# A change to a kernel

A Trainium2 kernel in raw Bass. Each change is traced through the code before it is run; then its result is given, and at the end why.

## The inputs

From the reference program:

~~~python
D_MODEL = 1024
BATCH = 1
SEQ = 256
DEPTH = 2
N_BRANCH = 4
MIX_W = 256
SGU_GROUPS = 4
SGU_CHUNK = 128
N_Q_HEADS = 4
N_KV_HEADS = 2
HEAD_DIM = 64
WINDOW = 128
ROT_DIM = HEAD_DIM // 4
ROPE_THETA = 500000.0
SHORT_CONV = 3
CONFORMER_CONV = 31
N_GROUPS = 4
EXPERTS_PER_GROUP = 4
N_EXPERTS = N_GROUPS * EXPERTS_PER_GROUP
TOP_K = 2
D_EXPERT = 256
EPS = 1e-6
IN_WIDTHS = (MIX_W, MIX_W,
             N_Q_HEADS * HEAD_DIM, N_KV_HEADS * HEAD_DIM, N_KV_HEADS * HEAD_DIM,
             MIX_W, MIX_W, MIX_W,
             MIX_W, MIX_W)
D_IN = sum(IN_WIDTHS)
kernel_name = 'hybrid_gated_branches_hier_moe'
_drawn_inputs = setup_inputs
def setup_inputs(seed: int = 0) -> dict:
    key = jax.random.key(seed)
    ks = jax.random.split(key, 32)
    L = DEPTH
    f32 = jnp.float32
    def nrm(k, shape, scale):
        return jax.random.normal(k, shape, dtype=f32) * scale
    def gain(k, shape):
        return 1.0 + nrm(k, shape, 0.02)
    return {
        'x': nrm(ks[0], (BATCH, SEQ, D_MODEL), 1.0),
        'positions': jnp.broadcast_to(jnp.arange(SEQ, dtype=jnp.int32)[None], (BATCH, SEQ)),
        'norm1_g': gain(ks[1], (L, D_MODEL)),
        'w_in': nrm(ks[2], (L, D_MODEL, D_IN), D_MODEL ** -0.5),
        'sgu_ln_g': gain(ks[3], (L, MIX_W)),
        'sgu_ln_b': nrm(ks[4], (L, MIX_W), 0.02),
        'sgu_w': nrm(ks[5], (L, SGU_GROUPS, SGU_CHUNK, SGU_CHUNK), SGU_CHUNK ** -0.5),
        'sgu_b': gain(ks[6], (L, SGU_GROUPS, SGU_CHUNK)),
        'q_norm_g': gain(ks[7], (L, HEAD_DIM)),
        'k_norm_g': gain(ks[8], (L, HEAD_DIM)),
        'sinks': nrm(ks[9], (L, N_Q_HEADS), 0.5),
        'conv3_w': nrm(ks[10], (L, SHORT_CONV, MIX_W), SHORT_CONV ** -0.5),
        'conv31_w': nrm(ks[11], (L, CONFORMER_CONV, MIX_W), CONFORMER_CONV ** -0.5),
        'conv31_b': nrm(ks[12], (L, MIX_W), 0.02),
        'cnorm_g': gain(ks[13], (L, MIX_W)),
        'cnorm_b': nrm(ks[14], (L, MIX_W), 0.02),
        'w_branch': nrm(ks[15], (L, N_BRANCH, MIX_W, D_MODEL), MIX_W ** -0.5),
        'w_gate': nrm(ks[16], (L, D_MODEL, N_BRANCH * D_MODEL), D_MODEL ** -0.5),
        'b_gate': nrm(ks[17], (L, N_BRANCH * D_MODEL), 0.02),
        'w_o': nrm(ks[18], (L, D_MODEL, D_MODEL), D_MODEL ** -0.5),
        'norm2_g': gain(ks[19], (L, D_MODEL)),
        'w_group': nrm(ks[20], (L, D_MODEL, N_GROUPS), D_MODEL ** -0.5),
        'b_group': nrm(ks[21], (L, N_GROUPS), 0.01),
        'w_expert': nrm(ks[22], (L, D_MODEL, N_EXPERTS), D_MODEL ** -0.5),
        'b_expert': nrm(ks[23], (L, N_EXPERTS), 0.01),
        'w_e_gate': nrm(ks[24], (L, N_EXPERTS, D_MODEL, D_EXPERT), D_MODEL ** -0.5),
        'w_e_up': nrm(ks[25], (L, N_EXPERTS, D_MODEL, D_EXPERT), D_MODEL ** -0.5),
        'w_e_down': nrm(ks[26], (L, N_EXPERTS, D_EXPERT, D_MODEL), D_EXPERT ** -0.5),
    }
def setup_inputs(seed=0):
    import zlib
    import numpy as np
    out = dict(_drawn_inputs(seed))
    spreads = {}
    factors = {'sgu_ln_g': 20.708,
     'sgu_ln_b': 13.836,
     'q_norm_g': 4.017,
     'k_norm_g': 6.623,
     'sinks': 69.518,
     'cnorm_g': 12.097,
     'cnorm_b': 12.986,
     'b_gate': 3.25,
     'b_group': 90.123,
     'b_expert': 20.924,
     'sgu_b': 5.951,
     'norm2_g': 3.518}
    for name, (base, spread) in spreads.items():
        noise = np.random.default_rng([zlib.crc32(name.encode()), seed]).standard_normal(out[name].shape)
        drawn = base * np.exp(spread * noise) if base else spread * noise
        out[name] = __import__('jax').numpy.asarray(drawn.astype(out[name].dtype))
    for name, factor in factors.items():
        out[name] = (out[name] * factor).astype(out[name].dtype)
    return out
~~~

## The kernel

This version passes the check below. Parts that the changes do not touch are left out, as marked.

~~~python
from contextlib import ExitStack
import numpy as np
import concourse.bass as bass
from concourse import mybir
F32 = mybir.dt.float32
F32R = mybir.dt.float32r
I32 = mybir.dt.int32
ALU = mybir.AluOpType
ACT = mybir.ActivationFunctionType
AX = mybir.AxisListType.X
P = 128
EPS = 1e-6
ROPE_THETA = 500000.0
NEG = -1.0e30
RAW = 4
PART = 4
UNIT = 2048
DMAS = 2
def trunk(nc, x_in, positions, norm1_g, w_in, sgu_ln_g, sgu_ln_b, sgu_w, sgu_b, q_norm_g, k_norm_g, sinks,
          conv3_w, conv31_w, conv31_b, cnorm_g, cnorm_b, w_branch, w_gate, b_gate, w_o,
          norm2_g, w_group, b_group, w_expert, b_expert, w_e_gate, w_e_up, w_e_down, out):
    DEPTH, D, D_IN = w_in.shape
    SEQ = x_in.shape[1]
    T = SEQ // P
    KT = D // P
    NBR, MIX = w_branch.shape[1], w_branch.shape[2]
    CT = MIX // P
    GS = sgu_w.shape[1]
    HD = q_norm_g.shape[1]
    NQ = sinks.shape[1]
    NKV = (D_IN - 7 * MIX - NQ * HD) // (2 * HD)
    NH = NQ + NKV
    ROT = HD // 4
    HALF = ROT // 2
    K3, K31 = conv3_w.shape[1], conv31_w.shape[1]
    NG = w_group.shape[2]
    NE = w_expert.shape[2]
    EPG = NE // NG
    F = w_e_gate.shape[3]
    FT = F // P
    NR = NG + NE
# ... lines 42 to 48 left out
    NA, NM = len(units_a), len(units_m)
    assert all(n % r == 0 for n in (NA, NM) for r in (RAW, PART))
    G0, Y0, O0 = 10, 26, 30
    AHEAD = PART - 1
    def width(n, moe):
        kind, _, h = ("gu", 0, 0) if moe else units_a[n]
        return UNIT // 2 if kind == "in_last" or (kind == "out" and h == 1) else UNIT
    class At:
        def __init__(self, l, passes, moe):
            self.l, self.passes, self.moe = l, passes, moe
        def unit(self, n):
            return (self.l + 1) * NA + self.passes * NM + n if self.moe else self.l * NA + self.passes * NM + n
        def ring(self, n):
            return self.unit(n) + 1
        def slot(self, n, ring):
            return n % ring
        def landed(self, n):
            layers = self.l + 1 if self.moe else self.l
            return 16 * DMAS * (layers * (NA // RAW) + self.passes * (NM // RAW) + n // RAW + 1)
    with ExitStack() as ctx:
        def sb(name, shape, dt=F32):
            return ctx.enter_context(nc.sbuf_tensor(name, shape, dt))
        def sem(name):
            return ctx.enter_context(nc.semaphore(name))
# ... lines 73 to 101 left out
        NROW = K31 + 3 + K3
# ... lines 103 to 134 left out
        def take(n):
            at_small[0] += n
            return small[:, at_small[0] - n:at_small[0]]
        r1 = take(24 * T).rearrange("p (i t) -> p i t", t=T)
        r4 = take(12 * T * NG).rearrange("p (i t g) -> p i t g", t=T, g=NG)
        lg = take(T * NR).rearrange("p (t r) -> p t r", t=T)
        cmf = take(T * 8).rearrange("p (t m) -> p t m", t=T)
        cwf = take(NG * 16).rearrange("p (g m) -> p g m", g=NG)
        cwt = take(2 * NG * EPG).rearrange("p (q e) -> p q e", e=EPG)
        cnt = take(4 * NG).rearrange("p (i g) -> p i g", g=NG)
        pr = take(T * NE).rearrange("p (t g e) -> p t g e", t=T, g=NG)
        cmr = sb("cmr", [P, T, 16], F32R)
        tab_f = sb("tab_f", [P, 3, 8])
        tab = sb("tab", [P, 3, 8], I32)
# ... lines 149 to 180 left out
        def merged_part(h, q):
            return h[:, 4 * (q % 2):4 * (q % 2) + 4, P * (q // 2):P * (q // 2) + P]
        bank = [ctx.enter_context(nc.psum_tensor(f"bank{i}", [P, 512], F32)) for i in range(8)]
        landed = [sem(f"landed{i}") for i in range(RAW)]
        hi_done = sem("hi_done")
        split_done = sem("split_done")
# ... lines 187 to 194 left out
        def S(name):
            if name not in names:
                names[name] = sem(name)
            return names[name]
        DVE_STEPS = 157
        class Steps:
            def __init__(self, eng, s):
                self.eng, self.s, self.n = eng, s, 0
                self.base = 0
            def at(self, base):
                self.base, self.n = base, 0
            def do(self, ins):
                ins.then_inc(self.s, 1)
                self.n += 1
                self.eng.wait_ge(self.s, self.base + self.n)
            def mark(self, ins):
                ins.then_inc(self.s, 1)
                self.n += 1
                return self.n
            def upto(self, n):
                self.eng.wait_ge(self.s, self.base + n)
        block = ctx.enter_context(nc.Block())
        @block.sync
        def _(sp):
# ... lines 219 to 222 left out
            def norm_gains(l):
                sp.dma_start(g1[:, :], norm1_g[l].rearrange("(p c) -> p c", c=KT)).then_inc(par_g, 16)
# ... lines 225 to 240 left out
            def row(w, l):
                return w[l].unsqueeze(0).to_broadcast([P, w.shape[1]])
            def router_parameters(l):
                sp.dma_start(wr[:, :, 0:NG], w_group[l].rearrange("(p c) e -> p c e", c=KT)).then_inc(par_r, 16)
                sp.dma_start(wr[:, :, NG:NR], w_expert[l].rearrange("(p c) e -> p c e", c=KT)).then_inc(par_r, 16)
                sp.dma_start(rb[0:NG, :], b_group[l].unsqueeze(1)).then_inc(par_r, 16)
                sp.dma_start(rb[NG:NR, :], b_expert[l].unsqueeze(1)).then_inc(par_r, 16)
                sp.dma_start(g2[:, :], norm2_g[l].rearrange("(p c) -> p c", c=KT)).then_inc(par_r, 16)
# ... lines 249 to 285 left out
            def first_units(at, l):
                for n in range(AHEAD):
                    load(at, n, *units_a[n], l)
# ... lines 289 to 293 left out
            with sp.Fori(0, DEPTH) as l:
                before = sp.value_load(tab[0:1, 0, 7:8], min_val=0, max_val=DEPTH * (NG + 1))
                at = At(l, before, False)
                for n in range(AHEAD, NA):
                    load(at, n, *units_a[n], l)
                with sp.Fori(0, NG - 1) as g:
                    at = At(l, before + g, True)
                    for n, (kind, i, h) in enumerate(units_m):
                        load(at, n, kind, i, h, l, g * EPG + i, table=n == NM - 1)
                npass = sp.value_load(tab[0:1, 0, 6:7], min_val=NG, max_val=NG + 1)
                with sp.Fori(NG - 1, npass) as p:
                    g = sp.value_load(tab[0:1, 0, bass.ds(p, 1)], min_val=0, max_val=NG - 1)
                    at = At(l, before + p, True)
                    for n, (kind, i, h) in enumerate(units_m):
                        load(at, n, kind, i, h, l, g * EPG + i)
                nxt = (l + 1) % DEPTH
                first_units(At(l + 1, before + npass, False), nxt)
                sp.wait_ge(S("x_mid"), 4 * (l + 1))
                norm_gains(nxt)
                mixer_parameters(nxt)
                sp.wait_ge(S("gp_hi"), 2 * (before + l) + 2)
                router_parameters(nxt)
            for t in range(T):
# ... lines 317 to 325 left out
            def step(ins):
                ins.then_inc(pool_consts, 1)
                k[0] += 1
                pool.wait_ge(pool_consts, k[0])
# ... lines 330 to 367 left out
            def power(ready, dst, src, width, done, l):
                pool.wait_ge(S(ready), l + 1)
                g.tensor_tensor(dst, src, mhalf[:, 0:width], ALU.pow).then_inc(S(done), 1)
# ... lines 371 to 386 left out
        def _(act):
            a = nc.scalar
            def hi(at, n):
                slot = at.slot(n, RAW)
                act.wait_ge(landed[slot], at.landed(n))
                act.wait_ge(unit_used, at.ring(n))
                w = width(n, at.moe)
                a.activation(w_hi[:, at.slot(n, PART), 0:w], raw[:, slot, 0:w], ACT.Copy).then_inc(hi_done, 1)
            def used(at, n):
                act.wait_ge(unit_used, at.unit(n) + PART + 1)
            def pass_tokens(half, slot):
                a.activation(g_hi[:, 4 * half:4 * half + 4, :], xg[:, 4 * half:4 * half + 4, bass.ds(slot, P)],
                             ACT.Copy).then_inc(S("gp_hi"), 1)
            def scale_rows(l, n, t):
                act.wait_ge(S(n + "_rs"), l + 1)
                a.activation(xn[:, t, :, :], x[:, t, :].rearrange("q (p c) -> q c p", c=KT), ACT.Identity,
                             scale=rstd[:, t:t + 1]).then_inc(S(n + "_xa"), 1)
            act.wait_ge(S("angles"), 1)
            a.activation(cos_sin[:, :, :, :], rope[:, 0, 0:2, 0:2, :], ACT.Sin).then_inc(S("rope_ready"), 1)
            def square(t):
                a.activation(xn[:, t, :, :].rearrange("p k s -> p (k s)"), x[:, t, :], ACT.Square,
                             accum_out=ssq[:, t:t + 1]).then_inc(S("n1_ssq"), 1)
# ... lines 409 to 416 left out
            with act.Fori(0, DEPTH) as l:
                before = act.value_load(tab[0:1, 0, 7:8], min_val=0, max_val=DEPTH * (NG + 1))
                at = At(l, before, False)
                act.wait_ge(par_g, 16 * (l + 1))
                for k in range(KT):
# ... lines 422 to 424 left out
                act.wait_ge(par_a, 16 * 14 * (l + 1))
                a.activation(bg_hi[:, :], bg_raw[:, :], ACT.Copy).then_inc(S("bg_hi_done"), 1)
                for n in range(AHEAD, 6):
                    hi(at, n)
# ... lines 429 to 437 left out
                for t in range(T):
                    a.activation(qkv[:, t, :], bank[2 + t][:, :], ACT.Copy).then_inc(S("win_act"), 1)
                hi(at, 8)
                hi(at, 9)
                hi(at, 10)
                used(at, 5)
                a.activation(c_b[:, :, :].rearrange("p c s -> p (c s)"), bank[0][:, :], ACT.Copy).then_inc(S("win_act"), 1)
                a.activation(c_gate[:, :, :].rearrange("p c s -> p (c s)"), bank[1][:, :],
                             ACT.Copy).then_inc(S("win_act"), 1)
                hi(at, 11)
                hi(at, 12)
# ... lines 449 to 452 left out
                def gate(b):
                    used(at, G0 + 2 * b + 1)
                    for t in range(T):
                        if b == 6 and t == 0:
                            act.wait_ge(S("o_done"), l + 1)
                        a.activation(gates[:, b, t, :], bank[(2 * b + t + 1) % 4][:, :],
                                     ACT.Sigmoid).then_inc(S("gates_done"), 1)
                hi(at, 14)
                for t in range(T):
                    act.wait_ge(S("qk_tp"), T * l + t + 1)
                    a.activation(qk_t[:, t, :], bank[6 + t][:, 0:384], ACT.Copy).then_inc(S("qk_t_done"), 1)
                hi(at, 15)
                gate(0)
# ... lines 466 to 481 left out
                for i, b in enumerate((7, 4, 5)):
                    act.wait_ge(S("p_tp"), 3 * l + i + 1)
                    a.activation(p_t[:, 4 * i:4 * i + 4, :].rearrange("p a s -> p (a s)"), bank[b][:, :],
                                 ACT.Copy).then_inc(S("p_t_done"), 1)
                hi(at, 22)
                act.wait_ge(S("ya_done"), l + 1)
                a.activation(y_hi[:, 0, :], u_t[:, :], ACT.Copy).then_inc(S("y_hi_done"), 1)
                act.wait_ge(S("yc_done"), l + 1)
                a.activation(y_hi[:, 2, :], yc_out, ACT.Copy).then_inc(S("y_hi_done"), 1)
                hi(at, 23)
                gate(4)
                act.wait_ge(S("o_done"), l + 1)
                a.activation(y_hi[:, 1, :], bank[6][:, :], ACT.Copy).then_inc(S("y_hi_done"), 1)
                hi(at, 24)
                hi(at, 25)
                gate(5)
                hi(at, 26)
                act.wait_ge(S("dc_done"), l + 1)
                a.activation(d_sig[:, :, :].rearrange("p c s -> p (c s)"), d_acc[:, :, :].rearrange("p c s -> p (c s)"),
                             ACT.Square).then_inc(S("dsq_done"), 1)
                hi(at, 27)
                gate(6)
                hi(at, 28)
                gate(7)
                hi(at, 29)
                act.wait_ge(S("dv_done"), l + 1)
                a.activation(dn[1], dn[0], ACT.Ln).then_inc(S("dln_done"), 1)
                act.wait_ge(S("dln_done"), l + 1)
                a.activation(dn[1], dn[1], ACT.Exp, scale=-0.5).then_inc(S("dr0_done"), 1)
                act.wait_ge(S("dx_done"), l + 1)
                for c in range(CT):
                    a.activation(d_sig[:, c, :], d_acc[:, c, :], ACT.Silu, bias=cols[:, c, K31 + 2:K31 + 3],
                                 scale=cols[:, c, K31 + 1:K31 + 2]).then_inc(S("yd_done"), 1)
                act.wait_ge(S("yd_done"), CT * (l + 1))
                a.activation(y_hi[:, 3, :], d_sig[:, :, :].rearrange("p c s -> p (c s)"), ACT.Copy).then_inc(S("y_hi_done"), 1)
                for n in range(30, 33):
                    hi(at, n)
                for q in range(4):
                    act.wait_ge(S("m_tp"), 4 * l + q + 1)
                    a.activation(merged_part(h_hi, q), bank[q][:, :].rearrange("p (k s) -> p k s", k=4),
                                 ACT.Copy).then_inc(S("m_hi_done"), 1)
                for n in range(33, NA):
                    hi(at, n)
                at = At(l, before, True)
                hi(at, 0)
                hi(at, 1)
                for t in range(T):
                    act.wait_ge(S("x_mid"), 4 * l + 2 * t + 2)
                    a.activation(xn[:, t, :, :].rearrange("p k s -> p (k s)"), x[:, t, :], ACT.Square,
                                 accum_out=ssq[:, t:t + 1]).then_inc(S("n2_ssq"), 1)
                scale_rows(l, "n2", 0)
                act.wait_ge(par_r, 16 * 5 * (l + 1))
                for k in (0, 1, 4, 5):
                    act.wait_ge(S("n2_t"), 4 * l + k // 2 + 1)
                    a.activation(h32[:, k, :], bank[4 + k // 2][:, 256 * (k % 2):256 * (k % 2) + 256], ACT.Identity,
                                 scale=g2[:, k:k + 1]).then_inc(S("h32_act"), 1)
                for t in range(T):
                    if t == 0:
                        act.wait_ge(S("n2_xa"), l + 1)
                    else:
                        act.wait_ge(S("n2_xd"), l + 1)
                    a.activation(xt_hi[:, t, :, :], xn[:, t, :, :], ACT.Copy).then_inc(S("xt_hi_done"), 1)
                hi(at, 2)
                act.wait_ge(S("gd_done"), l + 1)
                a.activation(r4[:, 2, :, :].rearrange("p t g -> p (t g)"), r4[:, 1, :, :].rearrange("p t g -> p (t g)"),
                             ACT.Exp).then_inc(S("ge_done"), 1)
                for k in range(KT):
                    act.wait_ge(S("g_tp"), KT * l + k + 1)
                    a.activation(xg[:, k, :], bank[4 + k % 4][:, :], ACT.Identity,
                                 scale=g2[:, k:k + 1]).then_inc(S("g_act"), 1)
                    if k == 3:
                        act.wait_ge(S("dm_done"), l + 1)
                        a.activation(r1[:, 8, :], r1[:, 7, :], ACT.Exp).then_inc(S("x2_done"), 1)
                    if k == 5:
                        act.wait_ge(S("g_act"), KT * l + 4)
                        pass_tokens(0, 0)
                act.wait_ge(S("cmf_done"), l + 1)
                a.activation(cmr[:, :, 0:8], cmf[:, :, :], ACT.Copy).then_inc(S("cm_hi_done"), 1)
                act.wait_ge(S("tab_ready"), l + 1)
                act.wait_ge(S("g_act"), KT * (l + 1))
                pass_tokens(1, 0)
                npass = act.value_load(tab[0:1, 0, 6:7], min_val=NG, max_val=NG + 1)
                with act.Fori(0, npass) as p:
                    tile = act.value_load(tab[0:1, 1, bass.ds(p + 1, 1)], min_val=0, max_val=NG - 1)
                    PP = before + p
                    at = At(l, PP, True)
                    def silu(e):
                        act.wait_ge(unit_used, at.unit((1, 3, 6, 9)[e]) + PART + 1)
                        a.activation(sil[:, e % 2, :], bank[6 + e % 2][:, 0:F], ACT.Silu).then_inc(S("sil_done"), 1)
                    def hidden(e):
                        act.wait_ge(S("hid_tp"), EPG * PP + e + 1)
                        a.activation(hd_hi[:, e % 2, :, :].rearrange("p f s -> p (f s)"), bank[6 + e % 2][:, 0:F],
                                     ACT.Copy).then_inc(S("hd_hi_done"), 1)
                    a.activation(warm[:, 0:1], ones[0:1, 0:1], ACT.Silu)
                    hi(at, 3)
                    hi(at, 4)
                    silu(0)
                    hi(at, 5)
                    hidden(0)
                    hi(at, 6)
                    silu(1)
                    hi(at, 7)
                    hi(at, 8)
                    hidden(1)
                    hi(at, 9)
                    silu(2)
                    hi(at, 10)
                    hi(at, 11)
                    hidden(2)
                    silu(3)
                    pass_tokens(0, tile * P)
                    pass_tokens(1, tile * P)
                    ahead = At(l, PP + 1, True)
                    hi(ahead, 0)
                    hidden(3)
                    hi(ahead, 1)
                    for h in range(2):
                        if h == 0:
                            act.wait_ge(S("y_bank"), PP + 1)
                        else:
                            used(at, 11)
                        a.activation(z_hi[:, 512 * h:512 * h + 512], bank[4 + h][:, :], ACT.Copy).then_inc(S("z_hi_done"), 1)
                    hi(ahead, 2)
                for t in range(T):
                    act.wait_ge(S("x_out"), 2 * T * l + 2 * t + 2)
                    square(t)
                scale_rows(l + 1, "n1", 0)
        @block.vector
        def _(dve):
            v = nc.vector
            step = Steps(dve, dve_step)
            def lo(at, n):
                slot, part = at.slot(n, RAW), at.slot(n, PART)
                dve.wait_ge(hi_done, at.unit(n) + 1)
                w = width(n, at.moe)
                v.tensor_tensor(w_lo[:, part, 0:w], raw[:, slot, 0:w], w_hi[:, part, 0:w].bitcast(F32),
                                ALU.subtract).then_inc(split_done, 1)
            def pass_low(passes, half, slot):
                dve.wait_ge(S("gp_hi"), 2 * passes + half + 1)
                k = slice(4 * half, 4 * half + 4)
                v.tensor_tensor(g_lo[:, k, :], xg[:, k, bass.ds(slot, P)], g_hi[:, k, :].bitcast(F32),
                                ALU.subtract).then_inc(S("gp_lo"), 1)
            def bc(ap, shape, axis):
                return ap.unsqueeze(axis).to_broadcast(shape)
            v.memset(dpad[:, :, 0:K31 - 1], 0.0).then_inc(split_done, RAW)
            v.memset(bx[:, 0, 0:K3 - 1], 0.0).then_inc(unit_used, PART)
            v.memset(bx[:, 1, 0:K3 - 1], 0.0)
            step.do(v.memset(tab_f[:, :, :], 0.0))
            v.tensor_copy(tab[:, :, :], tab_f[:, :, :]).then_inc(S("tab_zero"), 1)
            dve.wait_ge(pos_loaded, 16)
            ang = rope[:, 0, 0:2, 0:2, :]
            cyc = rope[:, 1, 0:2, 0:2, :]
# ... lines 634 to 656 left out
            def rstd_input(l, n):
                dve.wait_ge(S(n + "_ssq"), T * (l + 1))
                v.tensor_scalar(ssq[:, :], ssq[:, :], 1.0 / D, EPS, ALU.mult, ALU.add).then_inc(S(n + "_ms"), 1)
            def scale_rows(l, n, t):
                dve.wait_ge(S(n + "_rs"), l + 1)
                v.tensor_scalar(xn[:, t, :, :], x[:, t, :].rearrange("q (p c) -> q c p", c=KT), rstd[:, t:t + 1], None,
                                ALU.mult).then_inc(S(n + "_xd"), 1)
# ... lines 664 to 671 left out
            with dve.Fori(0, DEPTH) as l:
                before = dve.value_load(tab[0:1, 0, 7:8], min_val=0, max_val=DEPTH * (NG + 1))
                step.at(n_first + DVE_STEPS * l)
                at = At(l, before, False)
                for k in range(KT):
                    dve.wait_ge(S("h_hi_done"), KT * l + 2 * (k // 2) + 2)
# ... lines 678 to 840 left out
                def conformer_low():
                    dve.wait_ge(S("y_hi_done"), 4 * (l + 1))
                    v.tensor_tensor(y_lo[:, 3, :], d_sig[:, :, :].rearrange("p c s -> p (c s)"),
                                    y_hi[:, 3, :].bitcast(F32), ALU.subtract).then_inc(S("y_lo_done"), 1)
                def merged_low(q):
                    dve.wait_ge(S("m_hi_done"), 4 * l + q + 1)
                    v.tensor_tensor(merged_part(h_lo, q), bank[q][:, :].rearrange("p (k s) -> p k s", k=4),
                                    merged_part(h_hi, q).bitcast(F32), ALU.subtract).then_inc(S("m_lo_done"), 1)
                def merge(n):
                    dve.wait_ge(S("gates_done"), 16 * l + 4 * n + 4)
                    def add(i):
                        t, h = i // 2, i % 2
                        dst = merged[:, t, 512 * h:512 * h + 512]
                        dve.wait_ge(S("y_evac"), 16 * l + 4 * n + i + 1)
                        if n > 1:
                            dve.wait_ge(S("m_add"), 12 * l + 4 * (n - 2) + i + 1)
                        v.tensor_tensor(dst, dst, gates[:, 2 * n + h, t, :], ALU.add).then_inc(S("m_add"), 1)
# ... lines 858 to 883 left out
                for n in range(32, NA):
                    lo(at, n)
                at_m = At(l, before, True)
                lo(at_m, 0)
                for i in range(4):
# ... lines 889 to 896 left out
                scale_rows(l, "n2", 1)
                lo(at, 1)
                dve.wait_ge(par_r, 16 * 5 * (l + 1))
                for k in (2, 3, 6, 7):
                    dve.wait_ge(S("n2_t"), 4 * l + k // 2 + 1)
                    v.tensor_scalar(h32[:, k, :], bank[4 + k // 2][:, 256 * (k % 2):256 * (k % 2) + 256], g2[:, k:k + 1], None,
                                    ALU.mult).then_inc(S("h32_dve"), 1)
                for t in range(T):
                    dve.wait_ge(S("xt_hi_done"), T * l + t + 1)
                    v.tensor_tensor(xt_lo[:, t, :, :], xn[:, t, :, :], xt_hi[:, t, :, :].bitcast(F32),
                                    ALU.subtract).then_inc(S("xt_lo_done"), 1)
                lo(at, 2)
                dve.wait_ge(S("lt_done"), l + 1)
                v.tensor_scalar(lt[:, :], bank[0][0:NR, 0:SEQ], rb[:, 0:1], None, ALU.add).then_inc(S("lt_sb"), 1)
                dve.wait_ge(S("lg_tp"), l + 1)
                step.do(v.tensor_copy(lg[:, :, :], bank[1][:, 0:T * NR].rearrange("p (t r) -> p t r", t=T)))
                gl = lg[:, :, 0:NG]
                el = lg[:, :, NG:NR].rearrange("p t (g e) -> p t g e", g=NG)
                b4 = lambda ap: bc(ap, [P, T, NG], 2)
                wi = lambda i: bc(widx[:, i, :], [P, T, NG], 1)
                def first_max(dst, val, m, i):
                    step.do(v.tensor_reduce(m, val, AX, ALU.max))
                    step.do(v.tensor_tensor(dst, val, b4(m), ALU.is_equal))
                    step.do(v.tensor_tensor(dst, dst, wi(0), ALU.mult))
                    step.do(v.tensor_reduce(r1[:, i, :], dst, AX, ALU.max))
                    step.do(v.tensor_tensor(dst, dst, b4(r1[:, i, :]), ALU.is_equal))
                goh, gm = r4[:, 0], r1[:, 0]
                first_max(goh, gl, gm, 1)
                v.tensor_copy(r4[:, 3], goh).then_inc(S("goh_done"), 1)
                v.tensor_tensor(r4[:, 1], gl, b4(gm), ALU.subtract).then_inc(S("gd_done"), 1)
                for i, w in ((12, 1), (13, 2)):
                    step.do(v.tensor_tensor(r4[:, 8], goh, wi(w), ALU.mult))
                    step.do(v.tensor_reduce(r1[:, i, :], r4[:, 8], AX, ALU.add))
                dve.wait_ge(S("rank_done"), l + 1)
                step.do(v.tensor_tensor(r4[:, 8], bank[2][:, 0:T * NG].rearrange("p (t g) -> p t g", t=T), goh, ALU.mult))
                step.do(v.tensor_reduce(r1[:, 11, :], r4[:, 8], AX, ALU.add))
                step.do(v.tensor_copy(cnt[:, 0, :], bank[2][:, T * NG:T * NG + NG]))
                rk, ov = r1[:, 11, :], r1[:, 14, :]
                step.do(v.tensor_scalar(ov, rk, float(P), None, ALU.is_ge))
                step.do(v.scalar_tensor_tensor(out=r1[:, 15, :], in0=r1[:, 12, :], scalar=float(P), in1=rk,
                                               op0=ALU.mult, op1=ALU.add))
                step.do(v.scalar_tensor_tensor(out=r1[:, 16, :], in0=r1[:, 13, :], scalar=float(P), in1=rk,
                                               op0=ALU.mult, op1=ALU.subtract))
                step.do(v.scalar_tensor_tensor(out=r1[:, 16, :], in0=r1[:, 16, :], scalar=float(2 * P - 1),
                                               in1=r1[:, 15, :], op0=ALU.add, op1=ALU.subtract))
                step.do(v.tensor_tensor(r1[:, 16, :], r1[:, 16, :], ov, ALU.mult))
                pos = r1[:, 17, :]
                step.do(v.tensor_tensor(pos, r1[:, 15, :], r1[:, 16, :], ALU.add))
                for t in range(T):
                    v.tensor_scalar(sel[:, t, :], iota[:, :], r1[:, 17, t:t + 1], None, ALU.is_equal).then_inc(S("sel_done"), 1)
                for t in range(T):
                    v.tensor_scalar(diag[:, t, :], ident[:, :], r1[:, 17, t:t + 1], None, ALU.mult).then_inc(S("diag_done"), 1)
                step.do(v.tensor_tensor(pr, el, bc(goh, [P, T, NG, EPG], 3), ALU.mult))
                ein, oh1, e2, oh2 = r4[:, 4], r4[:, 5], r4[:, 6], r4[:, 7]
                step.do(v.tensor_reduce(ein, pr.rearrange("p t g e -> p t e g"), AX, ALU.add))
                first_max(oh1, ein, r1[:, 3], 4)
                step.do(v.scalar_tensor_tensor(out=e2, in0=oh1, scalar=NEG, in1=ein, op0=ALU.mult, op1=ALU.add))
                first_max(oh2, e2, r1[:, 5], 6)
                v.tensor_tensor(r1[:, 7, :], r1[:, 5, :], r1[:, 3, :], ALU.subtract).then_inc(S("dm_done"), 1)
                dve.wait_ge(S("ge_done"), l + 1)
                step.do(v.tensor_reduce(r1[:, 9, :], r4[:, 2], AX, ALU.add))
                step.do(v.reciprocal(r1[:, 10, :], r1[:, 9, :]))
                step.do(v.tensor_scalar(cnt[:, 1, :], cnt[:, 0, :], float(P), None, ALU.is_gt))
                step.do(v.tensor_tensor(cnt[:, 2, :], cnt[:, 1, :], widx[:, 1, :], ALU.mult))
                step.do(v.tensor_tensor(cnt[:, 3, :], cnt[:, 1, :], widx[:, 2, :], ALU.mult))
                step.do(v.tensor_reduce(tab_f[:, 0, NG:NG + 1], cnt[:, 2, :], AX, ALU.add))
                step.do(v.tensor_reduce(tab_f[:, 1, NG:NG + 1], cnt[:, 3, :], AX, ALU.add))
                step.do(v.tensor_scalar(tab_f[:, 2, NG:NG + 1], tab_f[:, 1, NG:NG + 1], float(NG), None, ALU.add))
                step.do(v.tensor_reduce(tab_f[:, 0, 6:7], cnt[:, 1, :], AX, ALU.add))
                step.do(v.tensor_scalar(tab_f[:, 0, 6:7], tab_f[:, 0, 6:7], float(NG), None, ALU.add))
                step.do(v.tensor_tensor(tab_f[:, 0, 7:8], tab_f[:, 0, 7:8], tab_f[:, 0, 6:7], ALU.add))
                v.tensor_copy(tab[:, :, :], tab_f[:, :, :]).then_inc(S("tab_ready"), 1)
                dve.wait_ge(S("posb_done"), l + 1)
                v.tensor_copy(posb[:, :], bank[3][:, 0:SEQ]).then_inc(S("posb_read"), 1)
                pass_low(before + l, 0, 0)
                dve.wait_ge(S("x2_done"), l + 1)
                step.do(v.tensor_scalar(r1[:, 18, :], r1[:, 8, :], 1.0, None, ALU.add))
                step.do(v.reciprocal(r1[:, 19, :], r1[:, 18, :]))
                step.do(v.tensor_tensor(r1[:, 20, :], r1[:, 19, :], r1[:, 8, :], ALU.mult))
                step.do(v.tensor_tensor(r1[:, 19, :], r1[:, 19, :], r1[:, 10, :], ALU.mult))
                step.do(v.tensor_tensor(r1[:, 20, :], r1[:, 20, :], r1[:, 10, :], ALU.mult))
                step.do(v.tensor_tensor(r4[:, 9], oh1, b4(r1[:, 19, :]), ALU.mult))
                step.do(v.tensor_tensor(r4[:, 10], oh2, b4(r1[:, 20, :]), ALU.mult))
                step.do(v.tensor_tensor(r4[:, 9], r4[:, 9], r4[:, 10], ALU.add))
                step.do(v.tensor_tensor(cmf[:, :, 4:8], r4[:, 9], b4(ov), ALU.mult))
                v.tensor_tensor(cmf[:, :, 0:4], r4[:, 9], cmf[:, :, 4:8], ALU.subtract).then_inc(S("cmf_done"), 1)
                dve.wait_ge(S("cm_hi_done"), l + 1)
                v.tensor_tensor(cmr[:, :, 8:16], cmf[:, :, :], cmr[:, :, 0:8].bitcast(F32), ALU.subtract).then_inc(S("cm_lo_done"), 1)
                dve.wait_ge(S("cw_done"), l + 1)
                step.do(v.tensor_copy(cwf[:, :, :], bank[4][:, 0:NG * 16].rearrange("p (g n) -> p g n", g=NG)))
                v.tensor_tensor(cwt[:, :, :].rearrange("p (m g) e -> p g m e", m=2),
                                cwf[:, :, 0:8].rearrange("p g (m e) -> p g m e", m=2),
                                cwf[:, :, 8:16].rearrange("p g (m e) -> p g m e", m=2), ALU.add).then_inc(S("cw_read"), 1)
                assert step.n == DVE_STEPS, ("dve steps of a layer", step.n)
                dve.wait_ge(S("cw_read"), l + 1)
                dve.wait_ge(S("tab_ready"), l + 1)
                pass_low(before + l, 1, 0)
                v.memset(sel_t.bitcast(F32), 0.0).then_inc(S("selt_done"), 1)
                npass = dve.value_load(tab[0:1, 0, 6:7], min_val=NG, max_val=NG + 1)
                with dve.Fori(0, npass) as p:
                    tile = dve.value_load(tab[0:1, 1, bass.ds(p, 1)], min_val=0, max_val=NG - 1)
                    tile_next = dve.value_load(tab[0:1, 1, bass.ds(p + 1, 1)], min_val=0, max_val=NG - 1)
                    cw = dve.value_load(tab[0:1, 2, bass.ds(p, 1)], min_val=0, max_val=2 * NG - 1)
                    PP = before + p
                    at = At(l, PP, True)
                    cwf2 = cwt.rearrange("p q e -> p (q e)")
                    def hidden(e):
                        dve.wait_ge(S("sil_done"), EPG * PP + e + 1)
                        v.scalar_tensor_tensor(out=hid[:, e % 2, :], in0=sil[:, e % 2, :],
                                               scalar=cwf2[:, bass.ds(cw * EPG + e, 1)], in1=bank[6 + e % 2][:, F:2 * F],
                                               op0=ALU.mult, op1=ALU.mult).then_inc(S("hid_done"), 1)
                    def hidden_lo(e):
                        dve.wait_ge(S("hd_hi_done"), EPG * PP + e + 1)
                        v.tensor_tensor(hd_lo[:, e % 2, :, :].rearrange("p f s -> p (f s)"), bank[6 + e % 2][:, 0:F],
                                        hd_hi[:, e % 2, :, :].rearrange("p f s -> p (f s)").bitcast(F32),
                                        ALU.subtract).then_inc(S("hd_lo_done"), 1)
                    lo(at, 3)
                    hidden(0)
                    lo(at, 4)
                    hidden_lo(0)
                    lo(at, 5)
                    hidden(1)
                    lo(at, 6)
                    lo(at, 7)
                    hidden_lo(1)
                    lo(at, 8)
                    hidden(2)
                    lo(at, 9)
                    lo(at, 10)
                    hidden_lo(2)
                    lo(at, 11)
                    hidden(3)
                    pass_low(PP + l + 1, 0, tile_next * P)
                    pass_low(PP + l + 1, 1, tile_next * P)
                    hidden_lo(3)
                    ahead = At(l, PP + 1, True)
                    lo(ahead, 0)
                    lo(ahead, 1)
                    dve.wait_ge(S("scattered"), PP + l + 1)
                    v.tensor_scalar(sel_t, posb[:, :], icol[:, bass.ds(tile, 1)], None, ALU.is_equal)
                    for h in range(2):
                        dve.wait_ge(S("z_hi_done"), 2 * PP + h + 1)
                        last = v.tensor_tensor(z_lo[:, 512 * h:512 * h + 512], bank[4 + h][:, :],
                                               z_hi[:, 512 * h:512 * h + 512].bitcast(F32), ALU.subtract)
                    last.then_inc(S("selt_done"), 1)
                    lo(ahead, 2)
                dve.wait_ge(S("scattered"), before + npass + l + 1)
                for i in range(4):
                    xs = x[:, i // 2, 512 * (i % 2):512 * (i % 2) + 512]
                    v.tensor_tensor(xs, bank[i][:, :], xs, ALU.add).then_inc(S("x_out"), 1)
                rstd_input(l + 1, "n1")
                scale_rows(l + 1, "n1", 1)
        @block.tensor
        def _(pe):
            mm = nc.tensor.matmul
            tp = nc.tensor.transpose
            def ready(at, n):
                pe.wait_ge(split_done, at.unit(n) + RAW + 1)
            def three(ps, a2, b2, first, last, shared=False):
                mm(ps, a2[0], b2[0], start=first, stop=False, skip_group_check=shared)
                mm(ps, a2[1], b2[0], start=False, stop=False, skip_group_check=shared)
                return mm(ps, a2[0], b2[1], start=False, stop=last, skip_group_check=shared)
            def parts(at, n, shape, **kw):
                s = at.slot(n, PART)
                return [w[:, s, :].rearrange(shape, **kw) for w in (w_hi, w_lo)]
            def both(pair, *ix):
                return [w[(slice(None),) + ix] for w in pair]
            H = [h_hi, h_lo]
            pe.wait_ge(pool_consts, 25)
            pe.wait_ge(S("tab_zero"), 1)
            with pe.Fori(0, DEPTH) as l:
                before = pe.value_load(tab[0:1, 0, 7:8], min_val=0, max_val=DEPTH * (NG + 1))
                at = At(l, before, False)
                pe.wait_ge(S("n1_xa"), l + 1)
                pe.wait_ge(S("n1_xd"), l + 1)
# ... lines 1072 to 1085 left out
                def tokens(job, b2, k, t, first, last, col=0, n=512, shared=False):
                    return three(bank[job][:, col:col + n], both(H, k, slice(P * t, P * t + P)), b2, first, last, shared)
                def channels(job, wp, k, kk, f, first, last):
                    fb = f % 2
                    return three(bank[job][:, 256 * fb:256 * fb + 256], both(wp, kk, slice(P * f, P * f + P)),
                                 both(H, k), first and fb == 0, last, True)
# ... lines 1092 to 1156 left out
                def score(ps, h, tq, tk):
                    r = slice(HD * (h // 2), HD * (h // 2) + HD)
                    return mm(ps, qk_t[r, tq, P * (h % 2):P * (h % 2) + P], qk_t[r, tk, 2 * P:3 * P], start=True, stop=True)
# ... lines 1160 to 1217 left out
                Y = [y_hi, y_lo]
# ... lines 1219 to 1238 left out
                def merged_tp(t):
                    for k in range(KT):
                        if k % 4 == 0:
                            pe.wait_ge(S("m_add"), 12 * l + 8 + 2 * t + k // 4 + 1)
                        last = tp(bank[2 * t + k // 4][:, P * (k % 4):P * (k % 4) + P], merged[:, t, P * k:P * k + P],
                                  ident[:, :])
                        if k % 4 == 3:
                            last.then_inc(S("m_tp"), 1)
                def project(n, t):
                    _, k0, tiles = units_a[n]
                    pe.wait_ge(S("m_lo_done"), 4 * l + 2 * t + k0 // 4 + 1)
                    ready(at, n)
                    wp = parts(at, n, "p (c m) -> p c m", c=2)
                    for c in range(tiles):
                        k = k0 + c
                        for h in range(2):
                            last = three(bank[4 + 2 * t + h][:, :], both(H, k, slice(P * t, P * t + P)),
                                         both(wp, c, slice(512 * h, 512 * h + 512)), k == 0, k == KT - 1)
                    if t == T - 1:
                        last.then_inc(unit_used, 1)
                    elif n == NA - 1:
                        last.then_inc(S("o_half"), 1)
                merged_tp(0)
                project(O0, 0)
                merged_tp(1)
                project(O0 + 1, 0)
                project(O0, 1)
                project(O0 + 1, 1)
                for n in range(O0 + 2, NA - 2):
                    project(n, 0)
                    project(n, 1)
                project(NA - 2, 0)
                project(NA - 1, 0)
                project(NA - 2, 1)
                project(NA - 1, 1)
                pe.wait_ge(S("n2_xa"), l + 1)
                pe.wait_ge(S("n2_xd"), l + 1)
                for k in range(KT):
                    for t in range(T):
                        c = 256 * (k % 2) + P * t
                        last = tp(bank[4 + k // 2][:, c:c + P], xn[:, t, k, :], ident[:, :])
                    if k % 2:
                        last.then_inc(S("n2_t"), 1)
                pe.wait_ge(par_r, 16 * 5 * (l + 1))
                pe.wait_ge(S("h32_act"), 4 * (l + 1))
                pe.wait_ge(S("h32_dve"), 4 * (l + 1))
                for k in range(KT):
                    last = mm(bank[0][0:NR, 0:SEQ], wr[:, k, :], h32[:, k, :], start=k == 0, stop=k == KT - 1)
                last.then_inc(S("lt_done"), 1)
                pe.wait_ge(S("lt_sb"), l + 1)
                for t in range(T):
                    last = mm(bank[1][:, NR * t:NR * t + NR], lt[:, P * t:P * t + P], ident[0:NR, 0:NR], start=True, stop=True)
                last.then_inc(S("lg_tp"), 1)
                pe.wait_ge(S("goh_done"), l + 1)
                mm(bank[2][:, 0:NG], below[:, :], r4[:, 3, 0, :], start=True, stop=True)
                mm(bank[2][:, NG:2 * NG], below[:, :], r4[:, 3, 1, :], start=True, stop=False)
                mm(bank[2][:, NG:2 * NG], ones[:, :], r4[:, 3, 0, :], start=False, stop=True)
                mm(bank[2][:, 2 * NG:3 * NG], ones[:, :], r4[:, 3, 0, :], start=True, stop=False)
                mm(bank[2][:, 2 * NG:3 * NG], ones[:, :], r4[:, 3, 1, :], start=False, stop=True).then_inc(S("rank_done"), 1)
                pe.wait_ge(S("sel_done"), T * (l + 1))
                pe.wait_ge(S("xt_lo_done"), T * (l + 1))
                for k in range(KT):
                    if k >= 4:
                        pe.wait_ge(S("g_act"), KT * l + k - 4 + 1)
                    for i in range(2 * T):
                        last = mm(bank[4 + k % 4][:, :], (xt_hi, xt_lo)[i % 2][:, i // 2, k, :], sel[:, i // 2, :],
                                  start=i == 0, stop=i == 2 * T - 1)
                    last.then_inc(S("g_tp"), 1)
                    if k == 3:
                        pe.wait_ge(S("diag_done"), T * (l + 1))
                        mm(bank[3][:, 0:SEQ], ones[:, :], diag[:, :, :].rearrange("p t s -> p (t s)"), start=True,
                           stop=True).then_inc(S("posb_done"), 1)
                for i in range(4):
                    if i == 3:
                        pe.wait_ge(S("posb_read"), l + 1)
                    mm(bank[i][:, :], bsel[0:4, 4, :], bsel[0:4, 0:4, :].rearrange("p b s -> p (b s)"), start=True, stop=False,
                       skip_group_check=True)
                pe.wait_ge(S("g_act"), KT * (l + 1))
                pe.wait_ge(S("tab_ready"), l + 1)
                pe.wait_ge(S("cm_lo_done"), l + 1)
                for g in range(NG):
                    for t in range(T):
                        last = mm(bank[4][:, 16 * g:16 * g + 16], sel[:, t, P * g:P * g + P], cmr[:, t, :],
                                  start=t == 0, stop=t == T - 1)
                last.then_inc(S("cw_done"), 1)
                def scatter():
                    for i in range(4):
                        t, h = i // 2, i % 2
                        for zz in (z_hi, z_lo):
                            last = mm(bank[i][:, :], sel_t[:, P * t:P * t + P], zz[:, 512 * h:512 * h + 512],
                                      start=False, stop=zz is z_lo, skip_group_check=True)
                    last.then_inc(S("scattered"), 1)
                npass = pe.value_load(tab[0:1, 0, 6:7], min_val=NG, max_val=NG + 1)
                with pe.Fori(0, npass) as p:
                    PP = before + p
                    at = At(l, PP, True)
                    G = [g_hi, g_lo]
                    HD_ = [hd_hi, hd_lo]
                    def gate_up(e, h, n):
                        if e == 0:
                            pe.wait_ge(S("gp_lo"), 2 * (PP + l) + h + 1)
                        ready(at, n)
                        wp = parts(at, n, "p (w c f) -> p w c f", w=2, c=4)
                        for c in range(4):
                            k = 4 * h + c
                            last = three(bank[6 + e % 2][:, :].rearrange("p (w f) -> p w f", w=2), both(G, k),
                                         [w[:, :, c, :] for w in wp], k == 0, k == KT - 1)
                        last.then_inc(unit_used, 1)
                    def hidden_tp(e):
                        pe.wait_ge(S("hid_done"), EPG * PP + e + 1)
                        for f in range(FT):
                            last = tp(bank[6 + e % 2][:, P * f:P * f + P], hid[:, e % 2, P * f:P * f + P], ident[:, :])
                        last.then_inc(S("hid_tp"), 1)
                    def down(e, n):
                        ready(at, n)
                        pe.wait_ge(S("hd_lo_done"), EPG * PP + e + 1)
                        wp = parts(at, n, "p (c m) -> p c m", c=FT)
                        for h in range(2):
                            if e == EPG - 1 and h == 1:
                                last.then_inc(S("y_bank"), 1)
                            for f in range(FT):
                                last = three(bank[4 + h][:, :], both(HD_, e % 2, f), both(wp, f, slice(512 * h, 512 * h + 512)),
                                             e == 0 and f == 0, e == EPG - 1 and f == FT - 1)
                        last.then_inc(unit_used, 1)
                    gate_up(0, 0, 0)
                    gate_up(0, 1, 1)
                    gate_up(1, 0, 2)
                    hidden_tp(0)
                    gate_up(1, 1, 3)
                    pe.wait_ge(S("selt_done"), PP + l + 1)
                    down(0, 4)
                    gate_up(2, 0, 5)
                    hidden_tp(1)
                    gate_up(2, 1, 6)
                    down(1, 7)
                    gate_up(3, 0, 8)
                    hidden_tp(2)
                    gate_up(3, 1, 9)
                    down(2, 10)
                    hidden_tp(3)
                    scatter()
                    down(3, 11)
                pe.wait_ge(S("selt_done"), before + npass + l + 1)
                scatter()
_INS = ['x', 'positions', 'norm1_g', 'w_in', 'sgu_ln_g', 'sgu_ln_b', 'sgu_w', 'sgu_b', 'q_norm_g', 'k_norm_g', 'sinks',
        'conv3_w', 'conv31_w', 'conv31_b', 'cnorm_g', 'cnorm_b', 'w_branch', 'w_gate', 'b_gate', 'w_o',
        'norm2_g', 'w_group', 'b_group', 'w_expert', 'b_expert', 'w_e_gate', 'w_e_up', 'w_e_down']
def kernel(**inputs):
    import concourse.bacc as bacc
    from concourse.bass_utils import run_bass_kernel_spmd
    nc = bacc.Bacc("TRN2", target_bir_lowering=False, num_devices=1, dynamic_dma_scratch_size=1024)
    arrays, args = {}, []
    for name in _INS:
        a = np.ascontiguousarray(inputs[name])
        arrays[f"in_{name}"] = a
        args.append(nc.dram_tensor(f"in_{name}", a.shape, mybir.dt.from_np(a.dtype), kind="ExternalInput").ap())
    args.append(nc.dram_tensor("out_x", inputs["x"].shape, F32, kind="ExternalOutput").ap())
# ... lines 1396 to 1399 left out
~~~

## The check

Each version is built for the chip and then run in the instruction-level simulator with its race detector on. The run must end, and the outputs must be finite and agree with the reference within bounds. A version can fail by a data race, a semaphore race, a deadlock, NaN or inf, wrong values, a read of memory that it has not written, or a refusal by the build. The simulator fills memory that was never written with NaN and refuses most reads of bytes that still belong to an earlier tile. The race detector takes semaphore waits and drains, with what follows from them, as order. Queue order serves between TensorE's matmuls and transposes, except in the row-tile case below; on another engine it does not order a compute instruction's write after an earlier compute instruction's read, whatever the distance. It also counts as data races, when nothing orders them, two engines on one PSUM bank and 32-partition quadrant, reads included; two matmuls from different row tiles of one tiling mode into one bank and quadrant; and two Pool instructions in which different Q7 cores both read or both write the same 16 partitions, the cores being counted from each operand's start partition. A wait on an engine's compute instruction covers its earlier compute instructions. Most reads of SBUF or PSUM bytes last written under another tensor's name are refused, padding included.

## Change 1, to the kernel above

~~~diff
--- before.py
+++ after.py
@@ -555,8 +555,6 @@
                     if k == 5:
                         act.wait_ge(S("g_act"), KT * l + 4)
                         pass_tokens(0, 0)
-                act.wait_ge(S("cmf_done"), l + 1)
-                a.activation(cmr[:, :, 0:8], cmf[:, :, :], ACT.Copy).then_inc(S("cm_hi_done"), 1)
                 act.wait_ge(S("tab_ready"), l + 1)
                 act.wait_ge(S("g_act"), KT * (l + 1))
                 pass_tokens(1, 0)
@@ -980,6 +978,8 @@
                 step.do(v.tensor_tensor(r4[:, 9], r4[:, 9], r4[:, 10], ALU.add))
                 step.do(v.tensor_tensor(cmf[:, :, 4:8], r4[:, 9], b4(ov), ALU.mult))
                 v.tensor_tensor(cmf[:, :, 0:4], r4[:, 9], cmf[:, :, 4:8], ALU.subtract).then_inc(S("cmf_done"), 1)
+                dve.wait_ge(S("cmf_done"), l + 1)
+                v.tensor_copy(cmr[:, :, 0:8], cmf[:, :, :]).then_inc(S("cm_hi_done"), 1)
                 dve.wait_ge(S("cm_hi_done"), l + 1)
                 v.tensor_tensor(cmr[:, :, 8:16], cmf[:, :, :], cmr[:, :, 0:8].bitcast(F32), ALU.subtract).then_inc(S("cm_lo_done"), 1)
                 dve.wait_ge(S("cw_done"), l + 1)
@@ -1313,7 +1313,7 @@
                         pe.wait_ge(S("posb_read"), l + 1)
                     mm(bank[i][:, :], bsel[0:4, 4, :], bsel[0:4, 0:4, :].rearrange("p b s -> p (b s)"), start=True, stop=False,
                        skip_group_check=True)
-                pe.wait_ge(S("g_act"), KT * (l + 1))
+                pe.wait_ge(S("g_act"), KT * l + 5)
                 pe.wait_ge(S("tab_ready"), l + 1)
                 pe.wait_ge(S("cm_lo_done"), l + 1)
                 for g in range(NG):
~~~

### Trace

1. The diff, hunk by hunk.
   - Hunk 1 (ACT): removes the wait on `cmf_done` and the Copy into `cmr[:, :, 0:8]` that incremented `cm_hi_done`. It stood after the `for k in range(KT)` loop.
   - Hunk 2 (DVE): adds a wait on `cmf_done` and `v.tensor_copy(cmr[:, :, 0:8], cmf[:, :, :])`, which increments `cm_hi_done`.
   - Hunk 3 (PE): before the `cw` matmuls into `bank[4]`, `g_act` is awaited at `KT * l + 5` instead of `KT * (l + 1)`.

2. Is the new copy legal and ordered after its source? `cmf` is [P, 2, 8] and `cmr[:, :, 0:8]` is [P, 2, 8], both in SBUF, and VectorE may write there. The F32R output is a form DVE already writes in `cmr[:, :, 8:16]`. `cmf[:, :, 4:8]` goes through `step.do`. `cmf[:, :, 0:4]` increments `cmf_done`, and DVE waits for l + 1. The Trainium skill's VectorE page says the DRAIN does not make a same-engine read-after-write safe, and here the semaphore does so. The subtraction then waits on `cm_hi_done`, so it too sees finished data.

3. Semaphore counts: `cmf_done`, `cm_hi_done` and `cm_lo_done` each gain one per layer from DVE alone, so l + 1 is exact at l = 0 and l = 1. The copy is not a `step.do`, so `DVE_STEPS` stays at 157. No cycle appears, because DVE waits only on its own earlier instructions there.

4. Are `cmr` and `cmf` safe to rewrite at l = 1? PE's reads of `cmr` end in `cw_done`, which DVE awaits in layer 0. PE issued those matmuls after `cm_lo_done`, so that wait also covers the DVE reads of `cmf`. This closes.

5. Is five enough for the `cw` matmuls? Gather k uses `bank[4 + k % 4]`: k = 4 uses bank 4, 5 uses bank 5, 6 uses bank 6, 7 uses bank 7. At l = 0, `g_act` = 5 means the ACT read of bank 4 at k = 4 has completed. The `cw` write to bank 4 is therefore ordered.

6. What else rested on `g_act` = 8? The next PE writer of banks 6 and 7 is `gate_up`, with `bank[6 + e % 2]`. At l = 0, p = 0, before = 0, `gate_up(0, 0, 0)` writes bank 6 over all 128 partitions. ACT reads that bank at k = 6: `a.activation(xg[:, k, :], bank[4 + k % 4][:, :], ...)`, raising `g_act` to 7.

7. Does `gp_lo` supply the order? `gate_up(0, 0, 0)` waits for 2 * (0 + 0) + 0 + 1 = 1. That increment is `pass_low(before + l, 0, 0)`, which waits on `gp_hi` = 1. ACT raises it in `pass_tokens(0, 0)` under `if k == 5`. This covers ACT's reads for k = 0 to 5 and stops before k = 6.

8. Do the other PE waits reach further?
   - `ready(at, 0)` needs `lo(at_m, 0)`, issued before the gathers.
   - `tab_ready` follows `ge_done`, before ACT's k loop.
   - `cm_lo_done` follows `x2_done` (ACT at k = 3), `gp_hi` = 1 (after k = 5) and the copy. Formerly `cm_hi_done` came from ACT after k = 7 and so covered k = 6 as well. Now it is DVE's own.
   - `posb_read` precedes `pass_low(before + l, 0, 0)`.
   - The gather loop's last wait, at k = 7, is `g_act` = 4.
   - The PE `value_load` waits on no ACT instruction.
   
   Both former routes to k = 6 are gone. All lines on this route are printed.

9. Bank 7: `gate_up(1, 0, 2)` follows `gate_up(0, 1, 1)`, which waits for `gp_lo` = 2. That implies `gp_hi` = 2 from `pass_tokens(1, 0)`, issued after ACT's wait for `g_act` = 8. Bank 7 is safe, but this wait comes after `gate_up(0, 0, 0)` has already written bank 6.

10. Later trips: for p = 1 and the last p, `gate_up(0, 0, n)` needs the `gp_lo` of the previous pass's `pass_low`, whose ACT source is issued after all eight reads. The gap exists only at p = 0, and at l = 1 it repeats with 2 * (before + 1) + 1. Banks 4 and 5 for `down(0, 4)` come after `gp_lo` = 2, so they close.

11. Weighing: the moved copy is sound, and the bank 4 wait is sufficient for bank 4. The fault is ACT's k = 6 read of bank 6 against the first `gate_up` matmul with `start` true. No chain of waits orders them, on any schedule. The Trainium skill's PSUM page says a TensorE write and a ScalarE access on one bank and quadrant at once is a collision. The forecast is a reported data race on bank 6 in layer 0, ahead of any value comparison.

Verdict before the run: it fails with a data race (chance of passing: 4 in 100).

### Result

The version failed with a data race.

~~~text
PsumBankConflict: PSUM bank conflict (core 0): PE WRITE(bank6) and the earlier Activation READ(bank6) both use PSUM bank 6, partitions 0-31, and nothing orders them: the earlier instruction is Activation instruction #122 and engine PE is only synchronized with Activation instructions through #121.
Prior Instruction I-1505 : ACT Activation wait:S[g_tp]>=R[Activation_tmp_1502] out=[dt.float32@gates_set+3072:[[8192, 128], [1, 512]]] in=[dt.float32@bank6_set:[[512, 128], [1, 512]], 0, dt.float32@g2_set+6:[[8, 128], [1, 1]], 0] func=ActivationFunctionType.Identity  update:S[g_act]++1
Current Instruction I-4583 :  PE Matmult wait:S[split_done]>=R[PE_tmp_4580] out=[dt.float32@bank6_set:[[512, 128], [1, 512]]] in=[dt.float32r@w_hi_set:[[8192, 128], [1024, 2], [1, 256]], dt.float32r@y_lo_set+1024:[[2048, 128], [1, 128]]] start_tensor_calc=True stop_tensor_calc=False tile_size=(128, 128) tile_position=(0, 0) 
~~~

## Trying a fix

Step 6 found it: `g_act` at `KT * l + 5` leaves bank 6 uncovered. I-1505 is the k = 6 read (`g2_set+6`), Activation #122; PE knows only #121. I-4583 is `gate_up`'s write. A full wait after `cw_done` spares the earlier `cw` matmuls.

~~~diff
--- before.py
+++ after.py
@@ -1322,4 +1322,5 @@
                                   start=t == 0, stop=t == T - 1)
                 last.then_inc(S("cw_done"), 1)
+                pe.wait_ge(S("g_act"), KT * (l + 1))
                 def scatter():
                     for i in range(4):
~~~

Before any `gate_up`, PE now waits for all eight evacuations, so banks 6 and 7 are ordered in both layers. ACT raises the count from gathers PE issued earlier and from `dm_done`, so no cycle arises. The `cw` matmuls still need only bank 4 and keep `KT * l + 5`. A leftover risk is ACT's dropped `cmf_done` wait with buffers declared in left-out lines; its next writes appear covered by `tab_ready` and `unit_used`. Chance of passing: 92 in 100.

The patched version passed the check.

The run confirms that the added wait orders the reported pair and that no further fault shows in the check; the patched version was not run on a chip. The patch cures the fault and keeps the change's early `cw` matmuls and its DVE copy. The overlap of the first `gate_up` with the k = 6 evacuation was the fault itself; the only permitted overlap that the patch gives up is the one with the k = 7 evacuation. By the code, `KT * l + 7` would do there, since `gp_lo` already covers bank 7 (not run). The wait could also stand just before `gate_up(0, 0, 0)`.

## Why change 1 failed

Two engines on one PSUM bank and quadrant need a chain of waits or drains between them; the rule is the check's. In the passing kernel two things gave it: the wait `KT * (l + 1)`, and `cm_lo_done` through ACT's Copy into `cmr` after the loop. The change removed both.

The PSUM page says an overlap raises `PSUM_COLLISION` and mostly gives wrong reads. A run on a chip could therefore end with that error and wrong values whenever the timing lets the two accesses meet (not run).

The trace in hindsight. The forecast was right. Steps 6 to 8 decided it and hold: they named the read, the first `gate_up`, and `gp_hi` stopping after k = 5. Recounted at l = 0, the k = 7 gather waits for 7 - 4 + 1 = 4, the changed wait is 5, the k = 6 read raises `g_act` to 7, and the old wait was 8. The result settles that no other wait covered the read. The patched version keeps the DVE copy from steps 2 to 4 and `KT * l + 5` from step 5, and its pass supports both.

To carry over. When one engine's wait on another's PSUM accesses is lowered to fit the next bank used, or a hand-off between them is moved to another engine, check every later access to the other banks for a chain that still reaches the other engine's last earlier access to the same bank and quadrant. Here that was PE's write against ACT's read.
